# A change to a kernel

A Trainium2 kernel in raw Bass. Each change is traced through the code before it is run; then its result is given, and at the end why.

## The inputs

From the reference program:

~~~python
D_MODEL = 1024
BATCH = 1
SEQ = 256
DEPTH = 2
MIX_WIDTH = D_MODEL
RWKV_WIDTH = MIX_WIDTH // 2
HEAD_SIZE = 64
RWKV_HEADS = RWKV_WIDTH // HEAD_SIZE
DECAY_LORA = 64
AAA_LORA = 64
MV_LORA = 32
GATE_LORA = 128
RWKV_COLS = 3 * RWKV_WIDTH + DECAY_LORA + AAA_LORA + GATE_LORA
POOL_WIDTH = MIX_WIDTH - RWKV_WIDTH
POOL_WINDOWS = (2, 4, 8, 16)
POOL_GROUP = POOL_WIDTH // len(POOL_WINDOWS)
IN_COLS = RWKV_COLS + POOL_WIDTH
GN_EPS = 64e-5
NORM_EPS = 1e-6
N_KEYS = 128
N_EXPERTS = N_KEYS * N_KEYS
PEER_HEADS = 8
PEER_QDIM = 256
PEER_HALF = PEER_QDIM // 2
PEER_TOPK = 16
TOK_BLOCK = 128
N_A_LAYERS = DEPTH // 2
N_B_LAYERS = DEPTH - N_A_LAYERS
D_RNN = D_MODEL
LRU_HEADS = 4
LRU_BLOCK = D_RNN // LRU_HEADS
CONV_WIDTH = 4
LRU_C = 8.0
MLA_HEADS = 16
QK_NOPE = 64
QK_ROPE = 32
V_HEAD = 64
Q_LORA = 384
KV_LORA = 256
ROPE_THETA = 10000.0
Q_BLOCK = 128
ATTN_SCALE = 1.0 / math.sqrt(QK_NOPE + QK_ROPE)
N_EXPERTS_2 = N_KEYS * N_KEYS
PEER_HALF_2 = PEER_QDIM // 2
def setup_inputs(seed=0):
    out = dict(first_inputs(seed))
    for name, value in second_inputs(seed + 1).items():
        if name != "x":
            out[name + "_2"] = value
    return out
def setup_inputs(seed=0):
    import zlib
    import numpy as np
    out = dict(_drawn_inputs(seed))
    spreads = {}
    factors = {'ln1_g': 4.77,
     'w_up': 5.05,
     'a0': 3.014,
     'a_up': 3.254,
     'vres_down': 5.455,
     'vres_mu': 6.845,
     'vres_v0': 5.183,
     'vres_up': 5.301,
     'k_k': 43.416,
     'k_a': 4.692,
     'r_k': 3.383,
     'lnx_g': 23.485,
     'lnx_b': 21.514,
     'pool_scale': 5.471,
     'ln2_g': 3.833,
     'lnf_g': 3.636,
     'norm_mix_g_2': 2.712,
     'norm_ffn_g_2': 3.09,
     'lru_ba_2': 8.0,
     'lru_bx_2': 5.598,
     'kv_ada_b_2': 5.929,
     'kv_norm_g_2': 8.0,
     'mla_kv_latent_g_2': 7.328,
     'mla_q_latent_g_2': 8.0,
     'final_g_2': 7.761}
    for name, (base, spread) in spreads.items():
        noise = np.random.default_rng([zlib.crc32(name.encode()), seed]).standard_normal(out[name].shape)
        drawn = base * np.exp(spread * noise) if base else spread * noise
        out[name] = __import__('jax').numpy.asarray(drawn.astype(out[name].dtype))
    for name, factor in factors.items():
        out[name] = (out[name] * factor).astype(out[name].dtype)
    return out
~~~

## The kernel

This version passes the check below. Parts that the changes do not touch are left out, as marked.

~~~python
from contextlib import ExitStack, contextmanager
import numpy as np
import concourse.bass as bass
from concourse import mybir
F32 = mybir.dt.float32
F32R = mybir.dt.float32r
U32 = mybir.dt.uint32
I32 = mybir.dt.int32
ALU = mybir.AluOpType
ACT = mybir.ActivationFunctionType
AX = mybir.AxisListType
P = 128
# ... lines 13 to 15 left out
TT = T // P
# ... lines 17 to 20 left out
HEADS = 8
# ... lines 22 to 31 left out
LOWEST = -3.0e38
RAW = 4
SPL = 2
PCOLS = {}
def _cols(name, n):
    PCOLS[name] = (sum(k for _, k in PCOLS.values()), n)
_cols("c0", 8)
_cols("c1", 8)
for _l in range(4):
    _cols(f"ada_b{_l}", 48)
    _cols(f"mix_g{_l}", 8)
    _cols(f"ffn_g{_l}", 8)
for _l in range(2):
    _cols(f"mu{_l}", 15)
    for _n in ("w0", "a0", "k_k", "k_a", "r_k", "lnx_g", "lnx_b", "pool_scale"):
        _cols(f"{_n}{_l}", 4)
_cols("vres_v0", 4)
_cols("lnf_g", 8)
_cols("conv_w", 32)
for _n in ("conv_b", "ba", "bx", "lam", "kv_g", "final_g"):
    _cols(_n, 8)
_cols("kv_ada_b", 16)
_cols("ckv_g", 2)
_cols("cq_g", 3)
_cols("freq", 1)
_cols("sign", 1)
NPAR = sum(k for _, k in PCOLS.values())
SEGS = {}
IN_ORDER = [[12, 13, 4, 5, 6, 7, 0, 1, 2, 3, 8, 9, 10, 11, 14, 15, 16, 17],
            [12, 13, 18, 4, 5, 6, 7, 0, 1, 2, 3, 8, 9, 10, 11, 14, 15, 16, 17]]
FIRST = 16
ADA = {}
def _plan():
    n = w = 0
    for l in range(4):
        mix = [[("in0", 18), ("out0", 8)], [("in1", 19), ("out1", 8)],
               [("lin", 16), ("lout", 8)],
               [("dkv", 4), ("dq", 3), ("wo", 8)]][l]
        if l == 0:
            ADA[0] = (w, 48)
            w += 48
        for name, count in mix + [(f"q{l}", 16)]:
            SEGS[name] = (n, count, "w", w)
            n, w = n + count, w + count
        SEGS[f"u{l}"] = (n, KEYS, "u", l)
        n += KEYS
        if l < 3:
            ADA[l + 1] = (w, 48 + 16 * (l == 2))
            w += ADA[l + 1][1]
        SEGS[f"v{l}"] = (n, KEYS, "v", l)
        n += KEYS
    return w
NW = _plan()
TAKEN = {}
_e = 0
for _name in SEGS:
    TAKEN[_name] = _e
    if _name[0] != "v":
        _e += SEGS[_name][1]
TURNED = [6, 12, 18, 26]
FOLD_ORDER = [[], [0, 1, 2, 3, 4, 5], [0, 1, 2, 3, 4, 5], [6, 7, 0, 1, 2, 3, 4, 5]]
LATE_AT = 2 * G4 * T + 4 * (T + 16) + 15 * T
LRU_LATE = 8216
FOLD_AT = [[], [None, 2048, LATE_AT, LATE_AT + 1024, LATE_AT + 2048, None],
           [None, 2048, LRU_LATE, LRU_LATE + 1024, LRU_LATE + 2048, None], [None, 2048, 3072, 4096, 14080, 15104, 16128, 17152]]
FOLD_STEPS = (3, 5, 7, 9, 11, 13, 14, 15)
BELOW = 64
AT_TAIL, IN_NORM = 2, [0, 2, 2, 4]
FOLDS_BEFORE = [0, 0, 48, 96, 160]
# ... lines 101 to 109 stand in the diff
EB = 4
POOL_FROM, POOL_TO = 2, 4
GATE_BANKS = [4, 6]
GROUPS = T // 8
LRU_BANKS = [2, 4, 6, 2]
POOL_BANK = 4
NCONST = 14
PRODUCTS = []
for _name in ("LT", "L", "L2T", "T1T", "T2T", "At", "Bt", "Kt", "Vt",
              "Z0", "X1", "XT1", "Z1", "X2", "XT2", "Gm", "Z2", "X3", "XT3", "Z3", "X4", "XT4", "Z4", "XT5",
              "XA", "U0", "RpT", "Q", "W", "Y"):
    PRODUCTS += [(_name, 0), (_name, 1)]
BY_ACT = ("At", "Bt", "Kt", "Vt", "Gm", "XA", "U0")
NTH = {p: n for n, p in enumerate(PRODUCTS)}
PAIR_STEPS = NTH["W", 0] + 5
ACT_TH, DVE_TH = {}, {}
for _p in PRODUCTS[:NTH["W", 0]]:
    _of = ACT_TH if _p[0] in BY_ACT else DVE_TH
    _of[_p] = len(_of) + 1
def in_loops(eng, name, a, b, body):
    tiles_in_loops(eng, SEGS[name][0] + a, b - a, lambda n, j, k, i: body(n, j, k + a, i))
def tiles_in_loops(eng, first, count, body):
    k = 0
    while k < count and first + k < RAW:
        body(first + k, first + k, k, None)
        k += 1
    turns = (count - k) // 4
    if turns >= 2:
        with eng.Fori(0, turns) as i:
            for j in range(4):
                body(first + k + j + i * 4, first + k + j, k + j + i * 4, i)
        k += 4 * turns
    while k < count:
        body(first + k, first + k, k, None)
        k += 1
class Seen:
    def __init__(self, eng, chain):
        self.eng, self.chain_sem, self.base, self.here = eng, chain, {}, None
    def __call__(self, sem, k=1):
        if self.here is None:
            self.base[sem.name] = self.base.get(sem.name, 0) + k
            self.eng.wait_ge(sem, self.base[sem.name])
        else:
            i, per, got = self.here
            got[sem.name] = got.get(sem.name, 0) + k
            at = self.base.get(sem.name, 0) + got[sem.name]
            self.eng.wait_ge(sem, at if i is None else i * per[sem.name] + at)
    def skip(self, sem, k):
        if self.here is None:
            self.base[sem.name] = self.base.get(sem.name, 0) + k
        else:
            self.here[2][sem.name] = self.here[2].get(sem.name, 0) + k
    def link(self, ins, sem=None):
        sem = sem or self.chain_sem
        ins.then_inc(sem, 1)
        self(sem)
    @contextmanager
    def loop(self, turns, per):
        per = {s.name: k for s, k in per.items()}
        with self.eng.Fori(0, turns) as i:
            self.here = (i, per, {})
            yield i
            got = self.here[2]
        assert got == per, (got, per)
        self.here = None
        for s, k in per.items():
            self.base[s] = self.base.get(s, 0) + turns * k
def build(nc, x_in_dram, w_tiles, u_tiles, v_tiles, params, consts, lora, lru_w, mla_w, mla_uv, keys_t, pool_inv,
          positions, out):
    with ExitStack() as ctx:
        def sb(name, shape, dt=F32):
            return ctx.enter_context(nc.sbuf_tensor(name, shape, dt))
        def sem(name):
            return ctx.enter_context(nc.semaphore(name))
        arena = sb("arena", [P, KEYS * T])
        raw = sb("raw", [P, RAW, D])
        t_hi = sb("t_hi", [P, SPL, D], F32R)
        t_lo = sb("t_lo", [P, SPL, D], F32R)
        x = sb("x", [P, DC, T])
        h_both = sb("h_both", [P, DC, 2, T], F32R)
        h_hi, h_lo = h_both[:, :, 0, :], h_both[:, :, 1, :]
        mark = sb("mark", [P, 1])
        par = sb("par", [P, NPAR])
        cst = sb("cst", [P, 4, P])
        mods = sb("mods", [P, 48])
        mod_kv = sb("mod_kv", [P, 16])
        gain = sb("gain", [P, DC])
        c_act = sb("c_act", [P, 2, DC])
        acc = sb("acc", [P, D])
        v_first = sb("v_first", [P, G4, T])
        sel = sb("sel", [P, 3, T])
        minus_w = sb("minus_w", [P, T // 2])
        ps = ctx.enter_context(nc.psum_tensor("ps", [P, 8, 512], F32))
        row_sums = lambda bank: ps[:, bank:bank + 3:2, 0:1].rearrange("p t one -> p (t one)")
        rinv_all = ps[:, 2, 0:T]
        ident, ones, head_ones, iota = (cst[:, k, :] for k in range(4))
        def pcol(name):
            a, n = PCOLS[name]
            return par[:, a:a + n]
        def carve(spec):
            at, got = 0, {}
            for name, shape in spec:
                size = int(np.prod(shape))
                v = arena[:, at:at + size]
                if len(shape) > 1:
                    names = " ".join(f"a{k}" for k in range(len(shape)))
                    v = v.rearrange(f"p ({names}) -> p {names}", **{f"a{k}": s for k, s in enumerate(shape)})
                got[name] = v
                at += size
            assert at <= KEYS * T, at
            return got
        act_at = arena[:, :].rearrange("p (b q e t) -> p b q e t", b=KEYS // EB, e=EB, t=4)
        act_quads = arena[:, :].rearrange("p (b q x) -> p b q x", b=KEYS // EB, x=4 * EB)
        def act_slot(k, i):
            if i is None:
                return act_at[:, k // EB, :, k % EB, :]
            return act_at[:, bass.ds(i + k // EB, 1), :, k % EB, :].rearrange("p b q t -> p (b q) t")
        def act_quad(g):
            return act_quads[:, :, g, :] if isinstance(g, int) \
                else act_quads[:, :, bass.ds(g, 1), :].rearrange("p b q x -> p b (q x)")
        def by_quads(v):
            return v.rearrange("p (q t) -> p q t", t=4)
        quad = (G4, T)
        rk = carve([("A", quad), ("B", quad), ("zp", (4, T + 16)), ("rw", (15, T)), ("late", (3, D)), ("dec", quad),
                    ("d1", quad), ("Pinv", quad), ("Pprev", quad), ("kk", quad), ("kp", quad), ("tmp", quad),
                    ("Pc", quad), ("a", quad), ("gate", quad), ("K", quad), ("R", quad), ("bonus", quad), ("y", quad),
                    ("lora", (20, P)), ("masks", (NCONST, CH)), ("pa", (4, T + 16)), ("pb", (4, T + 16)),
                    ("inv", quad), ("omu", (16,)), ("hn", (3, 2 * HEADS))])
        wide = carve([("w", (DC, T))])["w"]
        pair_at = [{}, {}]
        at_rw = 2 * G4 * T + 4 * (T + 16)
        at_dec = LATE_AT + 3 * D
        at_y = at_dec + 13 * G4 * T
        at_lora = at_y + G4 * T
        at_pa = at_lora + 20 * P + NCONST * CH
        at_end = at_pa + 8 * (T + 16) + G4 * T + 16 + 6 * HEADS
        free = [(at_y, 2), (at_rw, 4), (at_rw + 12 * T, 1), (at_dec, 14), (at_dec + 8 * G4 * T, 2), (at_lora, 4),
                (at_pa, 2), (at_pa + 4 * (T + 16), 2), (at_end, 3)]
        assert at_end + 3 * 512 <= KEYS * T
        free = [a + 512 * k for a, n in free for k in range(n)]
        pair_blocks = [arena[:, a:a + 512].rearrange("p (j g k) -> p j g k", j=2, g=G4) for a in free]
        lr = carve([("w", (DC, T)), ("gate", (DC, T)), ("rp", (DC, T + 3)), ("xc", (DC, T)), ("late", (3, D)),
                    ("rg", (DC, T)), ("ig", (DC, T)), ("a", (DC, T)), ("tau", (DC, T)), ("sq", (DC, T)),
                    ("hs", (DC, T)), ("wts", (32, P)), ("sp", (5, DC))])
        assert LRU_LATE == 3 * DC * T + DC * (T + 3)
        ml = carve([("w", (DC, T)), ("ck", (2, T)), ("krz", (2, T)), ("cq", (3, T)), ("uq", (48, P)),
                    ("uk", (16, P)), ("uv", (2, D)), ("late", (4, D)), ("kn", (DC, T)), ("kr", (T,)), ("qn", (DC, T)),
                    ("qr", (4, T)), ("cos", (T,)), ("sin", (T,)), ("ang", (T,)), ("v", (TT, D)), ("mbias", (TT, T)),
                    ("s", (2, 2, TT, T)), ("pT", (2, TT, T)), ("posi", (T,)), ("posf", (T,)), ("posq", (TT,)),
                    ("posqi", (TT,)), ("st", (4, 8)), ("sq", (3, T)), ("rinv", (T,))])
        ml["tmp"] = ml["s"][:, 0].rearrange("p h q t -> p (h q) t")
        ml["qs"] = ml["pT"].rearrange("p h q t -> p (h q) t")
        def ml_at(name):
            return {"uq": DC * T + 7 * T}[name]
        choice = [("s2", (P,)), ("cand", (HEADS, 256)), ("c2", (256,)), ("eq", (HEADS // 2, TOPK, TOPK)),
# ... lines 265 to 269 left out
        assert SC_SLOT > STEPS + PAIRS + 2 and TK_SLOT > LATE > SC_SLOT + 2 and (LATE + 1) % EB == 0 and KEYS - LATE == GROUPS + 1
# ... lines 271 to 273 left out
        oh1 = sb("oh1", [P, 2, 4, P])
        by_row = sb("by_row", [P, 2 * TT])
        eps = sb("eps", [P, 2])
        root_of_row, rinv_of_row = by_row[:, 0:TT], by_row[:, TT:2 * TT]
        oh2 = sb("oh2", [P, 2, 4, P])
# ... lines 279 to 284 left out
        def late_acc(l, turn, i=None):
            a = FOLD_AT[l][turn]
            if a is None:
                return acc[:, :]
            return arena[:, a:a + D] if i is None else arena[:, bass.ds(i * D + a, D)]
# ... lines 290 to 311 left out
        hi_done = sem("hi_done")
        lo_done = sem("lo_done")
        lo_by_pool = sem("lo_by_pool")
# ... lines 315 to 435 left out
        fin = sem("fin")
        out_done = sem("out_done")
        block = ctx.enter_context(nc.Block())
        @block.sync
        def _(sp):
            sp.dma_start(par[:, :], params).then_inc(par_in, 16)
            sp.dma_start(cst[:, :, :], consts[:, 0:4, :]).then_inc(par_in, 16)
            sp.dma_start(x[:, :, :], x_in_dram).then_inc(x_in, 16)
            for k in range(FIRST):
                if k >= RAW:
                    sp.wait_ge(folded, k - RAW + 1)
                sp.dma_start(raw[:, k % RAW, :], w_tiles[ADA[0][0] + k]).then_inc(loaded[k % RAW], 16)
            for name, (first, count, source, s0) in SEGS.items():
                def load(n, j, k, i, name=name, source=source, s0=s0):
                    if i is None and n < RAW:
                        sp.wait_ge(folded, FIRST - RAW + n + 1)
                    elif i is None and name == "out0" and n - RAW < SEGS[name][0]:
                        sp.wait_ge(late0_folded, n - SEGS[name][0] + 16 - RAW + 1)
                    else:
                        sp.wait_ge(lo_done, n - RAW + 1)
                    slot = j % RAW
                    if source == "w":
                        src = w_tiles[bass.ds(s0 + k, 1)].rearrange("a p n -> p (a n)")
                    elif source == "u":
                        src = u_tiles[bass.ds(s0 * KEYS + k, 1)].rearrange("a p n -> p (a n)")
                    else:
                        src = v_tiles[s0, :, bass.ds(k, 1), :].rearrange("p a n -> p (a n)")
                    sp.dma_start(raw[:, slot, :], src).then_inc(loaded[slot], 16)
                if name == "in1":
                    for k in range(count):
                        load(first + k, first + k, IN_ORDER[1][k], None)
                    continue
                if name == "in0":
                    for k in range(count):
                        load(first + k, first + k, IN_ORDER[0][k], None)
                        if k < 16:
                            if k >= 4:
                                sp.wait_ge(mid_folded, k - 3)
                            sp.dma_start(dve_bufs[k % 4], w_tiles[ADA[0][0] + FIRST + k]).then_inc(mid_in[k % 4], 16)
                    for t in range(16):
                        if t < RAW:
                            sp.wait_ge(lo_done, count - RAW + t + 1)
                        else:
                            sp.wait_ge(late0_folded, t - RAW + 1)
                        slot = (count + t) % RAW
                        sp.dma_start(raw[:, slot, :], w_tiles[ADA[0][0] + 32 + t]).then_inc(loaded[slot], 16)
                    continue
                if name == "lin":
                    for k in range(count):
                        load(first + k, first + k, (k + 8) % 16, None)
                    continue
                for k in range(min(RAW, count)):
                    load(first + k, first + k, k, None)
                if count > RAW:
                    in_loops(sp, name, RAW, count, load)
            for c in range(DC):
                sp.wait_ge(fin, c + 1)
                sp.dma_start(out[:, c, :], wide[:, c, :]).then_inc(out_done, 16)
            sp.wait_ge(out_done, 16 * DC)
        @block.gpsimd
        def _(pool):
            seen = Seen(pool, chains["pool"])
            def fetch_late(l):
                first, count = ADA[l]
                pool.wait_ge(gated, T // 8 * l)
                for t in range(count):
                    if t >= 2:
                        pool.wait_ge(late_folded, FOLDS_BEFORE[l] + t - 1)
                    tile = 8 * FOLD_ORDER[l][t // 8] + t % 8
# ... lines 505 to 511 stand in the diff
                                       ALU.subtract).then_inc(lo_by_pool, 1)
            def middle_hots(l):
                n = T // 8
                pool.wait_ge(sel_ready, TT * (l + 1))
                pool.memset(act_slot(LATE, None), 1.0)
                pool.memset(arena[:, (LATE + 1) * T:KEYS * T], 1.0).then_inc(ones_in, 1)
                for m in range(n):
                    if m >= 2:
                        pool.wait_ge(gates_t, n * l + m - 1)
                    for q in range(POOL_FROM, POOL_TO):
                        t = 8 * m + q
                        ins = pool.tensor_scalar(hot_cols[m % 2][:, q, :], iota, sel[:, 1, t:t + 1], sel[:, 2, t:t + 1],
                                                 ALU.is_equal, ALU.mult)
                    ins.then_inc(pooled, 1)
            def moving_averages(l):
                zp, inv = rk["zp"], rk["inv"]
                pool.wait_ge(taken, TAKEN[f"in{l}"] + SEGS[f"in{l}"][1])
                pool.wait_ge(small_in, SMALL[f"mix{l}"])
                if l == 0:
                    pool.wait_ge(row_turned, 4)
                else:
                    pool.wait_ge(late_folded, FOLDS_BEFORE[l + 1])
                for k in range(4):
                    dst, back = (pa, pb)[k % 2], WINDOWS[k] // 2
                    if k == 0:
                        seen.link(pool.tensor_tensor(dst, zp[:, :, 16:], zp[:, :, 16 - back:16 + T - back], ALU.add))
                    else:
                        src = (pb, pa)[k % 2]
                        pool.tensor_copy(dst[:, k:, 0:back], src[:, k:, 0:back])
                        seen.link(pool.tensor_tensor(dst[:, k:, back:], src[:, k:, back:], src[:, k:, 0:T - back], ALU.add))
                for a, b in enumerate((pa, pb)):
                    ins = pool.tensor_tensor(b[:, a::2, :], b[:, a::2, :], inv[:, a::2, :], ALU.mult)
                seen.link(ins)
                for a, b in enumerate((pa, pb)):
                    ins = pool.tensor_tensor(b[:, a::2, :], b[:, a::2, :], zp[:, a::2, 16:], ALU.subtract)
                ins.then_inc(pool_ready, 1)
                seen(bonus_b)
                pool.tensor_tensor(rk["bonus"], rk["bonus"], rk["gate"], ALU.mult).then_inc(gate_bonus, 1)
            for l in range(4):
                if l:
                    if l == 2:
                        pool.wait_ge(arena_free, DC)
                    else:
                        pool.wait_ge(x_new, DC * l)
                    pool.wait_ge(row_turned, TURNED[l - 1] + IN_NORM[l])
                else:
                    pool.wait_ge(folded, FIRST - 2)
                if l < 2:
                    pool.dma_start(rk["lora"], lora[l]).then_inc(small_in, 16)
                    for h in (0, CH):
                        pool.dma_start(rk["masks"][h:h + CH], consts[h:h + CH, 0:NCONST, h:h + CH])\
                            .then_inc(small_in, 16)
                    pool.dma_start(rk["inv"], pool_inv).then_inc(small_in, 16)
                    moving_averages(l)
                elif l == 2:
                    pool.dma_start(lr["wts"], lru_w).then_inc(small_in, 16)
                else:
                    pool.dma_start(ml["posi"].bitcast(I32), positions[0:1, :].broadcast_to([P, T])).then_inc(pos_in, 16)
                    for tt in range(TT):
                        pool.dma_start(ml["posqi"][:, tt:tt + 1].bitcast(I32),
                                       positions[0:1, tt * P:(tt + 1) * P].rearrange("a p -> p a")).then_inc(pos_in, 16)
                    a = ml_at("uq")
                    pool.dma_start(arena[:, a:a + 64 * P].rearrange("p (m k) -> p m k", k=P), mla_w).then_inc(small_in, 16)
                    pool.dma_start(ml["uv"], mla_uv).then_inc(small_in, 16)
                pool.wait_ge(h_split, DC * HSPLIT[f"ffn{l}"])
                pool.dma_start(tk["keys"], keys_t[l]).then_inc(keys_in, 16)
                lower_halves(l)
                middle_hots(l)
                if l < 3:
                    fetch_late(l + 1)
        @block.scalar
        def _(act):
            seen = Seen(act, chains["act"])
            def upper(n, j, i, name):
                early = (FIRST if name == "in0" else FIRST + 16) // RAW
                turn = (j // RAW + 1 + early) if i is None else i + (j // RAW + 1 + early)
# ... lines 588 to 617 left out
            def at(k):
# ... lines 619 to 937 left out
            def peer(l):
                project(f"q{l}", lambda k, b: act.copy(tk["q"][:, at(k), :], ps[:, b:b + 1, 0:T]), f"u{l}")
# ... lines 940 to 949 left out
                for k in range(2, LATE + 2):
# ... lines 951 to 955 left out
                    if k in (SOFT + 3, STEPS + SOFT + 3):
# ... lines 957 to 960 left out
                    if k in (SOFT + 2, STEPS + SOFT + 2):
# ... lines 962 to 1005 left out
        def _(dve):
# ... lines 1007 to 1009 left out
            def lower(n, j, name):
                dve.wait_ge(hi_done, n + 1)
                tts(t_lo[:, j % SPL, :], raw[:, j % RAW, :], t_hi[:, j % SPL, :].bitcast(F32),
                    ALU.subtract).then_inc(lo_done, 1)
# ... lines 1014 to 1020 left out
            def at(k):
# ... lines 1022 to 1093 left out
            def fold_late(l, g, kc, i):
                at = FOLDS_BEFORE[l] * 8 + 64 * g + 16 * (kc // 2 + 1)
                dve.wait_ge(ada_in[kc % 2], at if i is None else i * 64 + at)
# ... lines 1097 to 1103 left out
                done = g * 8 + kc + 1 if i is None else i * 8 + (g * 8 + kc + 1)
# ... lines 1105 to 1435 left out
                normed_lat("cq", 3, "cq_g", cq_ready)
                ahead("wo")
                bc2 = lambda v: v.unsqueeze(1).broadcast_to([P, 2, T])
                for half in range(2):
                    dve.wait_ge(kv_out, 10 + 2 * half)
                    some = slice(2 * half, 2 * half + 2)
                    link(tts(ml["qr"][:, some, :], ml["qr"][:, some, :], bc2(cos), ALU.mult))
                    link(tts(ml["qs"][:, some, :], ml["qs"][:, some, :], bc2(sin), ALU.mult))
                    tts(ml["qr"][:, some, :], ml["qr"][:, some, :], ml["qs"][:, some, :], ALU.add).then_inc(rope_ready, 1)
                def scaled(h):
                    s, st = ml["s"][:, (h // 2) % 2, h % 2], ml["st"][:, h % 4]
                    if h % 2 == 0:
                        seen(sc_mm)
                    if h >= 4:
                        dve.wait_ge(pt_mm, h - 3)
                    link(stt(s, ps[:, h % 4, :].rearrange("p (q k) -> p q k", q=2), ATT_SCALE, ml["mbias"],
                             ALU.mult, ALU.add), sc_taken)
                    link(dve.tensor_reduce(st[:, 4:6], s, AX.X, ALU.max))
                    ts(st[:, 0:2], st[:, 4:6], -1.0, None, ALU.mult).then_inc(sc_ready, 1)
                def weights(h):
                    s, st = ml["s"][:, (h // 2) % 2, h % 2], ml["st"][:, h % 4]
                    seen(exp_done)
                    link(dve.reciprocal(st[:, 6:8], st[:, 2:4]))
                    for q in range(TT):
                        ins = ts(s[:, q, :], s[:, q, :], st[:, 6 + q:7 + q], None, ALU.mult)
                    ins.then_inc(p_ready, 1)
                def attended(j):
                    seen(av_up)
                    tts(h_lo[:, j, :], ps[:, 6, 0:T], h_hi[:, j, :].bitcast(F32), ALU.subtract).then_inc(h_split, 1)
                scaled(0)
                scaled(1)
                for j in range(AH // 2):
                    weights(2 * j)
                    weights(2 * j + 1)
                    for h in (2 * j + 2, 2 * j + 3):
                        if h < AH:
                            scaled(h)
                    if j >= 1:
                        attended(j - 1)
                modulation(3, [4, 5], 7, 8)
                attended(AH // 2 - 1)
            def first8(src, other, val, idx):
                link(dve.max(val[:, 0:8], src))
                dve.max_index(idx[:, 0:8], val[:, 0:8], src)
                return dve.match_replace(other, val[:, 0:8], src, LOWEST)
            def next8(other, val, idx):
                link(dve.max(val[:, 8:16], other))
                return dve.max_index(idx[:, 8:16], val[:, 8:16], other)
            val, idx, idf, cs, ci = tk["val"], tk["idx"].bitcast(U32), tk["idf"], tk["cs"], tk["ci"].bitcast(U32)
            hat, hatu, e, eq = tk["hat"], tk["hatu"].bitcast(U32), tk["e"], tk["eq"]
            half_shape = [P, HEADS // 2, TOPK, TOPK]
            def two(v, w, h=slice(0, HEADS)):
                return v.rearrange("p (h two) k -> p two h k", two=2)[:, w, h]
            def pair_sums(part):
                h = slice(4 * part, 4 * part + 4)
                return tts(tk["cand"][:, h].rearrange("p h (i j) -> p h i j", i=TOPK),
                           two(val, 0, h).unsqueeze(3).broadcast_to(half_shape),
                           two(val, 1, h).unsqueeze(2).broadcast_to(half_shape), ALU.add)
            def look_up(w, part, step):
                h = slice(4 * part, 4 * part + 4)
                if step == 0:
                    return tts(eq, hat[:, w, h].unsqueeze(3).broadcast_to(half_shape),
                               iota[:, 0:TOPK].unsqueeze(1).unsqueeze(1).broadcast_to(half_shape), ALU.is_equal)
                if step == 1:
                    return tts(eq, eq, two(idf, w, h).unsqueeze(2).broadcast_to(half_shape), ALU.mult)
                return dve.tensor_reduce(e[:, w, h], eq, AX.X, ALU.add)
            def sum_of_tile(l, k):
                j = SEGS[f"u{l}"][0] + k
                if k >= 2:
                    dve.wait_ge(copied, LATE * l + k - 1)
# ... lines 1506 to 1512 stand in the diff
                    lower(SEGS[f"u{l}"][0] + k, SEGS[f"u{l}"][0] + k, f"u{l}")
            def choose(l):
                name = f"u{l}"
                first = SEGS[name][0]
                def sel_out(tt):
                    seen(chosen_t)
                    cp(sel[:, :, tt * P:(tt + 1) * P], ps[:, 6 + tt, 0:3 * P].rearrange("p (w t) -> p w t", w=3))
                    odd = ps[:, 6 + tt, 2 * P:3 * P].rearrange("p (m two q) -> p m two q", two=2, q=4)[:, :, 1, :]
                    ts(minus_w[:, tt * P // 2:(tt + 1) * P // 2].rearrange("p (m q) -> p m q", q=4), odd, -1.0, None,
                       ALU.mult).then_inc(sel_ready, 1)
                for tt in range(TT):
                    for k in range(STEPS):
                        sum_of_tile(l, STEPS * tt + k)
                        if k < PAIRS:
                            if k % 4 == 0:
                                seen(score_out)
                            src = tk["sc"][:, tt, k, :]
                            link(first8(src, tk["s2"], val[:, k, :], idx[:, k, :]))
                            link(next8(tk["s2"], val[:, k, :], idx[:, k, :]), *([ranked] if tt and k == 15 else []))
                            if tt and k == 4:
                                sel_out(0)
                        elif k < RANK_PAIRS:
                            if k == PAIRS:
                                link(cp(idf, idx))
                            link(pair_sums(k - PAIRS))
                        elif k < SOFT:
                            h, third = 2 * ((k - RANK_PAIRS) // 3), (k - RANK_PAIRS) % 3
                            other = tk["cand"][:, h + 1, :]
                            if third == 0:
                                link(first8(tk["cand"][:, h, :], tk["c2"], cs[:, h, :], ci[:, h, :]))
                            elif third == 1:
                                next8(tk["c2"], cs[:, h, :], ci[:, h, :])
                                link(dve.max(cs[:, h + 1, 0:8], other))
                                dve.max_index(ci[:, h + 1, 0:8], cs[:, h + 1, 0:8], other)
                            else:
                                link(dve.match_replace(tk["c2"], cs[:, h + 1, 0:8], other, LOWEST))
                                link(next8(tk["c2"], cs[:, h + 1, :], ci[:, h + 1, :]))
                        elif k == SOFT:
                            tts(e[:, 2], cs, cs[:, :, 0:1].broadcast_to([P, HEADS, TOPK]), ALU.subtract)\
                                .then_inc(sm_in, 1)
                            ts(hatu[:, 0], ci, 4, None, ALU.logical_shift_right)
                            link(ts(hatu[:, 1], ci, TOPK - 1, None, ALU.bitwise_and))
                            link(cp(hat, hatu))
                        elif k < CHOSEN:
                            part, step = divmod(k - LOOK_UP, 3)
                            link(look_up(part // 2, part % 2, step))
                        else:
                            seen(sm_exp)
                            link(dve.tensor_reduce(tk["den"][:, 0, :], e[:, 2], AX.X, ALU.add))
                            link(dve.reciprocal(tk["den"][:, 1, :], tk["den"][:, 0, :]))
                            tts(e[:, 2], e[:, 2], tk["den"][:, 1, :].unsqueeze(2).broadcast_to([P, HEADS, TOPK]),
                                ALU.mult).then_inc(chosen, 1)
                        lower_of_tile(l, STEPS * tt + k)
                a = TT * STEPS
                for k in range(a, a + 4):
                    sum_of_tile(l, k)
                    lower_of_tile(l, k)
                sel_out(1)
            def gates(l):
                name = f"u{l}"
                first = SEGS[name][0]
                def rows(m):
                    return tts(hot_rows(l, m), iota.unsqueeze(1).broadcast_to([P, 8, P]),
                               sel[:, 0, 8 * m:8 * m + 8].unsqueeze(2).broadcast_to([P, 8, P]),
                               ALU.is_equal).then_inc(hot, 1)
                def columns(m):
                    if m >= 2:
                        dve.wait_ge(gates_t, GROUPS * l + m - 1)
                    for q in range(POOL_FROM):
                        t = 8 * m + q
                        ts(hot_cols[m % 2][:, q, :], iota, sel[:, 1, t:t + 1], sel[:, 2, t:t + 1], ALU.is_equal, ALU.mult)
# ... lines 1584 to 1595 left out
                for k in range(TT * STEPS + 4, LATE + 2):
                    sum_of_tile(l, k)
                    lower_of_tile(l, k)
                    if k == TT * STEPS + 4:
                        dve.wait_ge(sel_ready, TT * (l + 1))
                        columns(0)
                    elif k == TT * STEPS + 5:
# ... lines 1603 to 1619 left out
            def experts_out(l):
# ... lines 1621 to 1635 left out
                else:
                    groups = ADA[l + 1][1] // 8
                    def steps(a, count, g, i):
                        for k in range(count):
                            s = a + k
                            if i is None:
# ... lines 1642 to 1682 left out
                    if l == 0:
                        first_norm()
                    elif l == 1:
                        norm(pcol("mix_g1"), mods[:, 8:16], mods[:, 0:8], "in1")
                    else:
                        norm(pcol("mix_g2"), mods[:, 8:16], mods[:, 0:8], "lin")
                    if l < 2:
                        rwkv(l)
                    else:
                        lru()
                add_products(("out0", "out1", "lout", "wo")[l], mods[:, 16:24], f"q{l}")
                norm(pcol(f"ffn_g{l}"), mods[:, 32:40], mods[:, 24:32], f"q{l}", begun=True)
                lowers(f"q{l}")
                choose(l)
                gates(l)
                experts_out(l)
                if l == 1:
                    inverse_root()
                    seen(rinv_wide)
                    for c in range(DC):
                        scaled_by(x, pcol("lnf_g"), c, arena_free)
                    seen(arena_free, DC)
                elif l == 3:
                    inverse_root()
                    seen(rinv_wide)
                    for c in range(DC):
                        scaled_by(wide, pcol("final_g"), c, fin)
        @block.tensor
        def _(pe):
            seen = Seen(pe, None)
            mm = pe.matmul
            def products(name, a=0, b=None, fresh=False, chunks=range(DC), midway=None):
                first, count = SEGS[name][:2]
                def step(n, j, k, i, fresh=False):
                    pe.wait_ge(lo_done if fresh else hi_done, n + 1)
                    if not (TAKEN[name] == 0 and i is None and k < 2):
                        pe.wait_ge(taken, k + (TAKEN[name] - 1))
                    o = ps[:, j % 2, 0:T]
                    hi = t_hi[:, j % SPL, :].rearrange("p (c m) -> p c m", c=DC)
                    lo = t_lo[:, j % SPL, :].rearrange("p (c m) -> p c m", c=DC)
                    for m, c in enumerate(chunks):
                        if fresh:
                            if midway and m == DC // 2:
                                midway()
                            seen(h_split)
                        mm(o, hi[:, c, :], h_hi[:, c, :], start=(m == 0), stop=False)
                        mm(o, hi[:, c, :], h_lo[:, c, :], start=False, stop=False)
                        if fresh:
                            ins = mm(o, lo[:, c, :], h_hi[:, c, :], start=False, stop=(m == DC - 1))
                    if not fresh:
                        pe.wait_ge(lo_done, n + 1)
                        for c in range(DC):
                            ins = mm(o, lo[:, c, :], h_hi[:, c, :], start=False, stop=(c == DC - 1))
                    ins.then_inc(tile_used, 1)
                if fresh and TAKEN[name] == 0:
                    step(first, first, 0, None, True)
                    step(first + 1, first + 1, 1, None)
                    a = 2
                elif fresh:
                    step(first, first, 0, None, True)
                    a = 1
                in_loops(pe, name, a, b or count, step)
            def merged(l, a, b):
                name, first = f"u{l}", SEGS[f"u{l}"][0]
                def step(n, j, k, i):
                    pe.wait_ge(hi_done, n + 1)
                    pe.wait_ge(taken, k + (TAKEN[name] - 1))
                    hi = t_hi[:, j % SPL, :].rearrange("p (c m) -> p c m", c=DC)
                    lo = t_lo[:, j % SPL, :].rearrange("p (c m) -> p c m", c=DC)
                    for c in range(DC):
# ... lines 1753 to 1760 stand in the diff
                        ins = mm(ps[:, j % 2, 0:T], lo[:, c, :], h_hi[:, c, :], start=False, stop=(c == DC - 1))
                    ins.then_inc(tile_used, 1)
                in_loops(pe, name, a, b, step)
            def column_sums(src, bank, g):
                for m in range(8):
                    ins = mm(ps[:, bank, 8 * g + m:8 * g + m + 1], src[:, m * P:(m + 1) * P], ones[:, 0:1],
                             start=True, stop=True)
                ins.then_inc(row_turned, 1)
            def late_sums(l, a, b, bank):
                for turn in range(a, b):
                    column_sums(late_acc(l, turn), bank, FOLD_ORDER[l][turn])
            def row_squares(c, bank=2):
                seen(squares)
                for tt in range(TT):
                    ins = mm(ps[:, bank + 2 * tt, 0:1], wide[:, c, tt * P:(tt + 1) * P], ones[:, 0:1], start=(c == 0),
                             stop=(c == DC - 1))
                if c == DC - 1:
                    ins.then_inc(sumsq, 1)
            def spread_rows():
                seen(rinv_rows)
                for tt in range(TT):
                    ins = pe.transpose(ps[:, 2, tt * P:(tt + 1) * P], rinv_of_row[:, tt:tt + 1].broadcast_to([P, P]), ident)
                ins.then_inc(rinv_wide, 1)
            def keep_clock(n, bank):
                for _ in range(n):
                    mm(ps[:, bank, 0:T], ident, cst[:, 0:2, :].rearrange("p a k -> p (a k)"), start=True, stop=True)
            def squares_of_out(name):
                seen(squares_added)
                for c in (0, 6, 7):
                    if c:
                        pe.wait_ge(squares, DC * NORMS_BEFORE[name] + c + 1)
                    for tt in range(TT):
                        ins = mm(ps[:, 2 + 2 * tt, 0:1], wide[:, c, tt * P:(tt + 1) * P], ones[:, 0:1], start=(c == 0),
                                 stop=(c == DC - 1))
                seen.skip(squares, DC)
                ins.then_inc(sumsq, 1)
            def latent_squares(n):
                seen(lat_squares)
                for c in range(n):
                    ins = mm(ps[:, 2, 0:T], ones, ml["sq"][:, c, :], start=(c == 0), stop=(c == n - 1))
                ins.then_inc(lat_sums, 1)
            def head_sum(src, bank, done, ready=None):
                for b in range(2):
                    if ready:
                        seen(ready)
                    mm(ps[:, bank + b, :], head_ones, src[:, 2 * b:2 * b + 2, :].rearrange("p g t -> p (g t)"),
                       start=True, stop=True).then_inc(done, 1)
            def by_token(src, bank):
                for g in range(G4):
                    for tt in range(TT):
                        at = tt * HEADS + 2 * g
                        ins = mm(ps[:, bank, at:at + 2], src[:, g, tt * P:(tt + 1) * P], head_ones[:, 0:P:CH],
                                 start=True, stop=True)
                return ins
            def by_head(src, bank):
                wide_of = src.rearrange("p g t -> p (g t)").rearrange("p (a c) -> p a c", c=P)
                for g in range(G4):
                    for tt in range(TT):
                        ins = pe.transpose(ps[:, bank + g // 2, (g % 2) * T + tt * P:(g % 2) * T + (tt + 1) * P],
                                           wide_of[:, tt * G4 + g, :], ident)
                return ins
            def rwkv(l):
                rw, lw, name, s = rk["rw"], rk["lora"], f"in{l}", 2 + l
                products(name, 0, s + 2, fresh=True)
                pe.wait_ge(small_in, SMALL[f"mix{l}"])
                seen(lora_in, 2)
                for m in range(8):
                    mm(ps[:, 2 + m // 2, (m % 2) * T:(m % 2 + 1) * T], lw[:, m, :], rw[:, 12, :], start=True, stop=True)
                for m in range(4):
                    ins = mm(ps[:, 6 + m // 2, (m % 2) * T:(m % 2 + 1) * T], lw[:, 8 + m, :], rw[:, 13, :],
# ... lines 1831 to 2085 left out
            def peer(l):
# ... lines 2087 to 2099 left out
                marks = [(STEPS * tt + CHOSEN + 2, tt) for tt in range(TT)]
# ... lines 2101 to 2126 left out
                def step(n, j, k, i):
# ... lines 2128 to 2130 left out
                    one, last = (i is None and k == 0), (i is None and k == KEYS - 1)
# ... lines 2132 to 2138 left out
                    pe.wait_ge(lo_done, n + 1)
# ... lines 2140 to 2316 left out
~~~

## The check

Each version is built for the chip and then run in the instruction-level simulator with its race detector on. The run must end, and the outputs must be finite and agree with the reference within bounds. A version can fail by a data race, a semaphore race, a deadlock, NaN or inf, wrong values, a read of memory that it has not written, or a refusal by the build. The simulator fills memory that was never written with NaN and refuses most reads of bytes that still belong to an earlier tile.

## Change 1, to the kernel above

~~~diff
--- before.py
+++ after.py
@@ -101,9 +101,9 @@
 RANK_KEYS, PAIRS, RANK_PAIRS, SOFT, LOOK_UP, CHOSEN = 0, 16, 18, 30, 31, 43
 STEPS = 44
 LATE = TT * STEPS + 7
-POOL_LOWERS = TT * STEPS // 2
+POOL_LOWERS = TT * STEPS
 def by_pool(k):
-    return k % 2 == 1 and k < TT * STEPS
+    return k < TT * STEPS
 SMALL = {"mix0": 64, "mix1": 128, "mix2": 144, "mix3": 176}
 NORMS_BEFORE = {"out0": 1, "out1": 3, "lout": 6, "wo": 8}
 HSPLIT = {"ffn0": 3, "ffn1": 6, "ffn2": 9, "ffn3": 13, "wo": 11}
@@ -505,7 +505,7 @@
                     pool.dma_start(fold_bufs[t % 2], w_tiles[first + tile]).then_inc(ada_in[t % 2], 16)
             def lower_halves(l):
                 first = SEGS[f"u{l}"][0]
-                for k in range(1, TT * STEPS, 2):
+                for k in range(TT * STEPS):
                     j = first + k
                     pool.wait_ge(hi_done, j + 1)
                     pool.tensor_tensor(t_lo[:, j % SPL, :], raw[:, j % RAW, :], t_hi[:, j % SPL, :].bitcast(F32),
@@ -1506,7 +1506,7 @@
                     slot = act_slot(k - 2, None)
                     tts(slot, by_quads(ps[:, j % 2, 0:T]), slot, ALU.add).then_inc(taken, 1)
                 if k and by_pool(k - 1):
-                    dve.wait_ge(lo_by_pool, POOL_LOWERS * l + k // 2)
+                    dve.wait_ge(lo_by_pool, POOL_LOWERS * l + k)
                     dve.memset(mark[:, :], 0.0).then_inc(lo_done, 1)
             def lower_of_tile(l, k):
                 if not by_pool(k):
@@ -1753,8 +1753,8 @@
                         mm(ps[:, j % 2, :], hi[:, c, :], h_both[:, c, :, :].rearrange("p a t -> p (a t)"),
                            start=(c == 0), stop=False)
                     if by_pool(j - first):
-                        at = POOL_LOWERS * l + (j - first) // 2 + 1
-                        pe.wait_ge(lo_by_pool, at if i is None else i * 2 + at)
+                        at = POOL_LOWERS * l + (j - first) + 1
+                        pe.wait_ge(lo_by_pool, at if i is None else i + at)
                     else:
                         pe.wait_ge(lo_done, n + 1)
                     for c in range(DC):
~~~

### Trace

1. The diff, hunk by hunk.
 - Constants: `POOL_LOWERS` goes from 44 to 88 (TT = 2, STEPS = 44), and `by_pool(k)` is true for every k < 88 instead of the odd ones.
 - `lower_halves`: GpSimd writes `t_lo[:, j % SPL]` from `raw` and `t_hi` for k = 0..87, with one `lo_by_pool` increment each.
 - `sum_of_tile`: the VectorE wait on `lo_by_pool` becomes `88*l + k`, followed by the `mark` memset that increments `lo_done`.
 - `merged`: the TensorE wait becomes `88*l + (j-first) + 1`, and inside a device loop the term `i * 2` becomes `i`.

2. Counts on the GpSimd side. In layer 0, tile k brings `lo_by_pool` to k + 1, so tile 0 gives 1, tile 44 gives 45 and tile 87 gives 88. Layer 1 starts from 88, which matches `POOL_LOWERS * l`. The constant agrees with the loop.

3. Does VectorE signal `lo_done` correctly? At k = 1 it waits for 1, meaning tile 0 is lowered. At k = 45 it waits for 45, meaning tile 44. At k = 88, `by_pool(87)` holds and it waits for 88. `lower_of_tile` skips 0..87 and lowers 88 itself afterwards. The result is one `lo_done` per tile, in tile order. The loader's `wait_ge(lo_done, n - RAW + 1)` therefore still frees a raw slot only after its lower half is made.

4. Is the GpSimd operation legal, and is its input ready? All operands are in SBUF, and it is the same instruction as before on even slots too. `pool.wait_ge(hi_done, j + 1)` orders it after the upper half. Whether slot j % 2 of `t_lo` is free of TensorE's reads of tile j-2 depends on ACT's wait before overwriting `t_hi`, in the omitted body of `upper`. That part stays unseen.

5. Does a cycle of waits appear? VectorE at step k needs GpSimd's tile k-1, which needs `hi_done` for k-1. TensorE's tile k-1 needs `taken` only through tile k-3, which VectorE incremented at step k-1. Nothing printed waits on VectorE's later steps, so no deadlock shows.

6. Now TensorE, outside a device loop (`i is None`). Tile k waits for `88*l + k + 1`, exactly the increment for its own lower half. That path is sound.

7. TensorE inside the device loop. `tiles_in_loops` calls `body(first + k + j + i * 4, first + k + j, k + j + i * 4, i)`: four tiles per turn, with Python index j fixed at the turn-0 tile. The old code had two GpSimd tiles per turn, hence `i * 2 + at`. Now all four are GpSimd tiles, yet the wait is `at if i is None else i + at`. Take l = 0 and a loop starting at tile 0.
 - Turn 0, tile 0: waits for 1, needs 1. Correct.
 - Turn 1, tile 4: `at` = 1, waits for 2, needs 5.
 - Turn 5, tile 20: waits for 6, needs 21.
 - Turn 9, tile 36: waits for 10, needs 37.
 The wait falls short by 3i.

8. Does another wait in the same step cover this? `pe.wait_ge(hi_done, n + 1)` is the same event that releases GpSimd's subtract, so both engines start from it. `pe.wait_ge(taken, k + (TAKEN[name] - 1))` shows that tile k-2 was summed. VectorE's sum at step k comes after its step k-1 wait on `lo_by_pool` ≥ k-1, which proves lower halves only through tile k-2. The `lo_done` wait sits in the `else` branch and is not issued, since `by_pool(j - first)` is true. The intervening hi matmuls take time but order nothing; the Trainium architecture page says engines synchronize only through semaphores.

9. So for tile 4, `mm(ps[:, j % 2, 0:T], lo[:, c, :], h_hi[:, c, :], ...)` reads `t_lo[:, 0]` (relative parity) while GpSimd may still be writing it, and may take tile 2's lower half. The calls to `merged` are left out, so the exact loop bounds are unknown. The `i` branch exists for looped calls, and any run of eight or more tiles gives at least two turns. If a loop crossed tile 88, its base j would still pick the pool branch; those bounds are also unseen.

10. Weighing. The unordered read of `t_lo` by TensorE against GpSimd's write exists for each looped tile that GpSimd lowers, from turn 1 on, on every schedule, since no chain of waits joins them. Wrong values would only be its consequence. Only GpSimd increments `lo_by_pool`, in order, so a semaphore race does not rank first, and no hang shows. The forecast is that the race detector reports a data race on `t_lo` in layer 0's `u0` tiles.

Verdict before the run: it fails with a data race (chance of passing: 3 in 100).

### Result

The version failed with a data race.

~~~text
RaceCondition: Single-core race (core 0)
READ(t_lo) without proper synchronization with prior op WRITE(t_lo) which is Pool instruction #27, but this READ is only synchronized with Pool instructions through #26.
Prior Instruction I-1091 :  PL TensorTensor wait:S[hi_done]>=47 out=[dt.float32r@t_lo_set:[[2048, 128], [1, 1024]]] in=[dt.float32@raw_set+2048:[[4096, 128], [1, 1024]], dt.float32@t_hi_set:[[2048, 128], [1, 1024]]] op=AluOpType.subtract  update:S[lo_by_pool]++1
Current Instruction I-20928 :  PE Matmult wait:S[lo_by_pool]>=R[PE_tmp_20925] out=[dt.float32@ps_set:[[4096, 128], [1, 256]]] in=[dt.float32r@h_both_set:[[4096, 128], [1, 256]], dt.float32r@t_lo_set:[[2048, 128], [1, 128]]] start_tensor_calc=False stop_tensor_calc=False tile_size=(128, 128) tile_position=(0, 0) 
~~~

## Trying a fix

Step 7 found this. `hi_done` >= 47 fits j = 46, tile 4 of `u0`, which starts at 42: turn 1 awaits `lo_by_pool` 2, not 5. Pool #26 is likely tile 3, #27 tile 4. Step 9's crossing of tile 88 needs a split loop too.

~~~diff
--- before.py
+++ after.py
@@ -1755,5 +1755,5 @@
                     if by_pool(j - first):
                         at = POOL_LOWERS * l + (j - first) + 1
-                        pe.wait_ge(lo_by_pool, at if i is None else i + at)
+                        pe.wait_ge(lo_by_pool, at if i is None else i * 4 + at)
                     else:
                         pe.wait_ge(lo_done, n + 1)
@@ -1761,5 +1761,7 @@
                         ins = mm(ps[:, j % 2, 0:T], lo[:, c, :], h_hi[:, c, :], start=False, stop=(c == DC - 1))
                     ins.then_inc(tile_used, 1)
-                in_loops(pe, name, a, b, step)
+                cut = min(max(a, TT * STEPS), b)
+                in_loops(pe, name, a, cut, step)
+                in_loops(pe, name, cut, b, step)
             def column_sums(src, bank, g):
                 for m in range(8):
~~~

With `i * 4`, every looped tile awaits its own lower half. A loop over tiles 45 to 88, likely from `marks`, would judge tile 88 by base tile 48 and await count 89 in layer 0, a deadlock; `cut` sends tile 88 to `lo_done`. The split leaves tile order and counts alone. The remaining risk is an unprinted wait that assumed VectorE lowered the even tiles, or a growth of the TensorE program. Chance of passing: 87 in 100.

The patched version passed the check.

The run confirms that the two hunks together pass the check, though the patched version was not run on a chip. `i * 4 + at` cures the race and takes back nothing of the change. The split at `cut` rests on a guess at the left-out calls to `merged`. Step 9 calls the crossing possible only, so "needs a split loop too" claims more than the printed lines show. No run tested that hunk alone.

## Why change 1 failed

Where no other wait orders the read and nothing lowers the semaphore, a consumer's tile-by-tile wait in a device loop must grow each turn by as many increments as the producer makes for the tiles of one turn. Before the change, two Pool tiles a turn made `i * 2 + at` exact.

The rule comes from the code's arithmetic and the architecture page: engines synchronize only through semaphores. A chip would be exposed too: nothing stops TensorE reading stale or half-written lower halves. How often values would go wrong is not run.

The trace in hindsight. The forecast was right and the cause is the real one. Step 7 decided it, and step 8 rightly excluded the covering waits. Steps 7 and 9 assumed a loop starting at tile 0, since the calls to `merged` are left out; the message's tile 4 on a register wait fits that base. Step 4 left the reuse of `t_lo` slots open for the unseen body of `upper`. The patched version passed with the race detector on, so no race over that reuse was reported. Step 9 also noted that a loop crossing tile 88 would take the pool branch by its base j. The runs do not show whether such a loop exists; with the corrected multiplier it would matter, because tile 88 has no Pool increment of its own.

To carry over. When a change alters how many increments a producer makes for one turn of a consumer's loop, recompute the turn multiplier in that consumer's wait as well as its base, and test it on turn 1. Test the last turn too, where a branch chosen by the base tile may no longer hold.
